# A change to a kernel

A Trainium2 kernel in raw Bass. Each change is traced through the code before it is run; then its result is given, and at the end why.

## The inputs

From the reference program:

~~~python
D_MODEL = 1024
BATCH = 1
SEQ = 1024
DEPTH = 2
HEAD_DIM = 64
N_HEADS_A = D_MODEL // (2 * HEAD_DIM)
N_HEADS_B = D_MODEL // (2 * HEAD_DIM)
WIDTH_A = N_HEADS_A * HEAD_DIM
WIDTH_B = N_HEADS_B * HEAD_DIM
MIX_WIDTH = WIDTH_A + WIDTH_B
IN_COLS_A = 4 * WIDTH_A
IN_COLS = IN_COLS_A + 3 * WIDTH_B
D_DECAY_LORA = 64
D_AAA_LORA = 64
D_GATE_LORA = 128
DILATED_PAIRS = ((128, 1), (512, 4), (2048, 16))
ROPE_THETA = 10000.0
N_FOURIER_GROUPS = 8
FOURIER_GROUP = D_MODEL // N_FOURIER_GROUPS
D_FF = ((8 * D_MODEL // 3 + 127) // 128) * 128
N_EVEN = (DEPTH + 1) // 2
N_ODD = DEPTH // 2
RMS_EPS = 1e-6
LNX_EPS = 64e-5
L2_EPS = 1e-12
NEG_BIG = -1e30
F32 = jnp.float32
kernel_name = 'hybrid_rwkv7_dilated_fnet_block'
_drawn_inputs = setup_inputs
def setup_inputs(seed: int = 0) -> dict:
    key = jax.random.key(seed)
    ks = jax.random.split(key, 26)
    nrm = lambda k, shape, s: jax.random.normal(k, shape, F32) * s
    ident3 = lambda k, C, n: jnp.broadcast_to(jnp.array([0.0, 1.0, 0.0], F32)[None, :, None], (n, 3, C)) + nrm(k, (n, 3, C), 0.2)
    return {
        'x': nrm(ks[0], (BATCH, SEQ, D_MODEL), 1.0),
        'c': nrm(ks[1], (BATCH, D_MODEL), 1.0),
        'ada_w': nrm(ks[2], (DEPTH, D_MODEL, 6 * D_MODEL), D_MODEL ** -0.5),
        'ada_b': nrm(ks[3], (DEPTH, 6 * D_MODEL), 0.02),
        'norm_g': 1.0 + nrm(ks[4], (DEPTH, 4, D_MODEL), 0.05),
        'mix_in': nrm(ks[5], (N_EVEN, D_MODEL, IN_COLS), D_MODEL ** -0.5),
        'mix_conv': ident3(ks[6], IN_COLS_A, N_EVEN),
        'rwkv_w0': jax.random.uniform(ks[7], (N_EVEN, 2, WIDTH_A), F32, -6.0, -1.0),
        'rwkv_w1': nrm(ks[8], (N_EVEN, 2, WIDTH_A, D_DECAY_LORA), WIDTH_A ** -0.5),
        'rwkv_w2': nrm(ks[9], (N_EVEN, 2, D_DECAY_LORA, WIDTH_A), 0.1 * D_DECAY_LORA ** -0.5),
        'rwkv_a0': nrm(ks[10], (N_EVEN, 2, WIDTH_A), 0.5),
        'rwkv_a1': nrm(ks[11], (N_EVEN, 2, WIDTH_A, D_AAA_LORA), WIDTH_A ** -0.5),
        'rwkv_a2': nrm(ks[12], (N_EVEN, 2, D_AAA_LORA, WIDTH_A), 0.5 * D_AAA_LORA ** -0.5),
        'rwkv_g1': nrm(ks[13], (N_EVEN, WIDTH_A, D_GATE_LORA), WIDTH_A ** -0.5),
        'rwkv_g2': nrm(ks[14], (N_EVEN, D_GATE_LORA, WIDTH_A), D_GATE_LORA ** -0.5),
        'rwkv_k_k': 0.85 + nrm(ks[15], (N_EVEN, WIDTH_A), 0.1),
        'rwkv_k_a': 1.0 + nrm(ks[16], (N_EVEN, WIDTH_A), 0.1),
        'rwkv_r_k': nrm(ks[17], (N_EVEN, N_HEADS_A, HEAD_DIM), 0.1),
        'rwkv_lnx_w': 1.0 + nrm(ks[18], (N_EVEN, WIDTH_A), 0.05),
        'rwkv_lnx_b': nrm(ks[19], (N_EVEN, WIDTH_A), 0.02),
        'mix_out': nrm(ks[20], (N_EVEN, MIX_WIDTH, D_MODEL), MIX_WIDTH ** -0.5),
        'fnet_w': nrm(ks[21], (N_ODD, D_MODEL, D_MODEL), D_MODEL ** -0.5),
        'ffn_up': nrm(ks[22], (DEPTH, D_MODEL, 2 * D_FF), D_MODEL ** -0.5),
        'ffn_conv': ident3(ks[23], 2 * D_FF, DEPTH),
        'ffn_down': nrm(ks[24], (DEPTH, D_FF, D_MODEL), D_FF ** -0.5),
    }
def setup_inputs(seed=0):
    import zlib
    import numpy as np
    out = dict(_drawn_inputs(seed))
    spreads = {}
    factors = {'rwkv_w1': 8.0, 'rwkv_w2': 8.0, 'rwkv_lnx_w': 5.297, 'rwkv_lnx_b': 29.067}
    for name, (base, spread) in spreads.items():
        noise = np.random.default_rng([zlib.crc32(name.encode()), seed]).standard_normal(out[name].shape)
        drawn = base * np.exp(spread * noise) if base else spread * noise
        out[name] = __import__('jax').numpy.asarray(drawn.astype(out[name].dtype))
    for name, factor in factors.items():
        out[name] = (out[name] * factor).astype(out[name].dtype)
    return out
~~~

## The kernel

This version passes the check below. Parts that the changes do not touch are left out, as marked.

~~~python
from contextlib import ExitStack
import math
import numpy as np
import concourse.bass as bass
from concourse import mybir
F32 = mybir.dt.float32
F32R = mybir.dt.float32r
U32 = mybir.dt.uint32
ALU = mybir.AluOpType
ACT = mybir.ActivationFunctionType
AX = mybir.AxisListType
P = 128
D = 1024
S = 1024
KT = D // P
TT = S // P
HALF = 512
HD = 64
NH = 8
WA = NH * HD
# ... lines 21 to 26 stand in the diff
DECAY = -math.exp(-0.5)
NEG_BIG = -1e30
class Scope:
    def __init__(self, nc, ctx, name):
        self.nc, self.ctx, self.name = nc, ctx, name
        self.sems = []
    def sb(self, name, shape, dt=F32):
        return self.ctx.enter_context(self.nc.sbuf_tensor(f"{self.name}_{name}", shape, dt))
    def ps(self, name, shape, dt=F32):
        return self.ctx.enter_context(self.nc.psum_tensor(f"{self.name}_{name}", shape, dt))
    def sem(self, name):
        self.sems.append(self.nc.alloc_semaphore(f"{self.name}_{name}"))
        return self.sems[-1]
# ... lines 40 to 45 left out
class Chain:
    def __init__(self, eng, sem):
        self.eng, self.sem, self.n, self.base = eng, sem, 0, 0
    def link(self, ins):
        self.n += 1
        ins.then_inc(self.sem, 1)
# ... lines 52 to 156 stand in the diff
        s = Scope(nc, ctx, name)
        x = s.sb("x", [P, TT, D])
        sq = s.sb("sq", [P, D])
        ss = s.sb("ss", [P, TT])
        ms = s.sb("ms", [P, TT])
# ... lines 162 to 168 left out
        ps = s.ps("ps", [P, 4, HALF])
# ... lines 170 to 174 left out
        link_sem = s.sem("link")
        block = s.block()
        steps = [(half, f) for half in range(2) for f in range(KT)]
        @block.sync
        def _(sp):
            for t in range(TT):
                sp.dma_start(x[:, t, :], x_src[t * P:(t + 1) * P, :]).then_inc(x_loaded[t], 16)
            sp.dma_start(g[:, :], norm_row.rearrange("(t p) -> p t", p=P), allow_slow_non_contiguous=True).then_inc(col_loaded, 16)
            sp.dma_start(shift[:, :], mod_row[at:at + D].rearrange("(t p) -> p t", p=P), allow_slow_non_contiguous=True).then_inc(col_loaded, 16)
            sp.dma_start(scale[:, :], mod_row[at + D:at + 2 * D].rearrange("(t p) -> p t", p=P), allow_slow_non_contiguous=True).then_inc(col_loaded, 16)
        @block.scalar
        def _(act):
# ... lines 187 to 191 left out
            for n, (half, f) in enumerate(steps):
                act.wait_ge(h32_done, n + 1)
                nc.scalar.activation(h_hi[:, f, half * HALF:(half + 1) * HALF], h32[:, n % 4, :], ACT.Copy).then_inc(hi_done, 1)
# ... lines 195 to 209 left out
        def _(dve):
            def low_part(n):
                half, f = steps[n]
# ... lines 213 to 217 left out
            nc.vector.scalar_tensor_tensor(gain[:, :], scale[:, :], 1.0, g[:, :], ALU.add, ALU.mult).then_inc(gain_done, 1)
            dve.wait_ge(gain_done, 1)
            dve.wait_ge(ss_done, TT)
            nc.vector.tensor_scalar(ms[:, :], ss[:, :], 1.0 / D, RMS_EPS, ALU.mult, ALU.add).then_inc(ms_done, 1)
            dve.wait_ge(rstd_done, 1)
            for t in range(TT):
                nc.vector.tensor_scalar(x[:, t, :], x[:, t, :], rstd[:, t:t + 1], None, ALU.mult).then_inc(xs_done, 1)
            for n, (half, f) in enumerate(steps):
# ... lines 226 to 231 left out
                nc.vector.tensor_scalar(h32[:, n % 4, :], ps[:, n % 4, :], gain[:, f:f + 1], shift[:, f:f + 1],
                                        ALU.mult, ALU.add).then_inc(h32_done, 1)
# ... lines 234 to 237 left out
        def _(pe):
            for n, (half, f) in enumerate(steps):
                pe.wait_ge(xs_done, 4 * (half + 1))
                if n >= 4:
                    pe.wait_ge(h32_done, n - 3)
                for t in range(4):
                    ins = nc.tensor.transpose(ps[:, n % 4, t * P:(t + 1) * P], x[:, 4 * half + t, f * P:(f + 1) * P], ident[:, :])
                ins.then_inc(turned, 1)
def split_products(nc, out, a_hi, a_lo, b_hi, b_lo, first, last):
# ... lines 247 to 253 stand in the diff
    with ExitStack() as ctx:
        s = Scope(nc, ctx, "qkv")
        R = 4
# ... lines 257 to 265 left out
        ps = s.ps("ps", [P, 4, WA])
        pt = s.ps("pt", [P, 2, WA])
        raw_loaded = [s.sem(f"raw_loaded{j}") for j in range(R)]
        tab_loaded, hi_done, lo_done = s.sem("tab_loaded"), s.sem("hi_done"), s.sem("lo_done")
# ... lines 270 to 278 stand in the diff
                cb, k = divmod(n, KT)
# ... lines 280 to 285 stand in the diff
                if cb >= 2:
                    act.wait_ge(mm_done, TT * (cb - 1))
                for k in range(KT):
                    n = cb * KT + k
                    act.wait_ge(raw_loaded[n % R], 16 * (n // R + 1))
                    nc.scalar.activation(w_hi[:, cb % 2, k, :], w_raw[:, n % R, :], ACT.Copy).then_inc(hi_done, 1)
            def stage_out(cb, t):
                n = cb * TT + t
                if n >= 2:
                    act.wait_ge(stored[n % 2], 16 * (n // 2))
                if cb < 2:
                    act.wait_ge(turned, n + 1)
                    nc.scalar.activation(stage[:, n % 2, :], pt[:, n % 2, :], ACT.Copy).then_inc(staged, 1)
                    act.wait_ge(staged, n + 1)
                    dst = qk_d[cb].rearrange("(f p) s -> p f s", p=P)[:, :, t * P:(t + 1) * P]
                    act.dma_start(dst, stage[:, n % 2, :].rearrange("p (f s) -> p f s", f=4)).then_inc(stored[n % 2], 16)
                else:
                    act.wait_ge(mm_done, n + 1)
# ... lines 304 to 318 stand in the diff
                for k in range(KT):
                    n = cb * KT + k
                    pool.wait_ge(hi_done, n + 1)
                    nc.gpsimd.tensor_tensor(w_lo[:, cb % 2, k, :], w_raw[:, n % R, :], w_hi[:, cb % 2, k, :].bitcast(F32),
                                            ALU.subtract).then_inc(lo_done, 1)
            for cb in range(NC):
# ... lines 325 to 330 stand in the diff
                    n = cb * TT + t
                    src = ps[:, n % 4, :].rearrange("p (h e) -> p h e", h=NH)
                    c = rc[:, n % 2, :].rearrange("p (h e) -> p h e", h=NH)
# ... lines 334 to 338 left out
                    nc.vector.tensor_tensor(c, src, cb_t, ALU.mult).then_inc(rc_done, 1)
                    nc.vector.tensor_tensor(z[:, :, 0:HD // 2], src[:, :, HD // 2:HD], lo_t, ALU.mult)
                    nc.vector.tensor_tensor(z[:, :, HD // 2:HD], src[:, :, 0:HD // 2], hi_t, ALU.mult).then_inc(rs_done, 1)
                    dve.wait_ge(rc_done, n + 1)
                    dve.wait_ge(rs_done, n + 1)
# ... lines 344 to 349 stand in the diff
                pe.wait_ge(rot_done, n + 1)
                if n >= 2:
                    pe.wait_ge(staged, n - 1)
# ... lines 353 to 355 left out
            for cb in range(NC):
                pe.wait_ge(lo_done, KT * (cb + 1))
                for t in range(TT):
                    n = cb * TT + t
# ... lines 360 to 364 left out
                    for k in range(KT):
                        ins = split_products(nc, ps[:, n % 4, :], h_hi[:, k, t * P:(t + 1) * P], h_lo[:, k, t * P:(t + 1) * P],
                                             w_hi[:, cb % 2, k, :], w_lo[:, cb % 2, k, :], k == 0, k == KT - 1)
# ... lines 368 to 373 stand in the diff
        s = Scope(nc, ctx, "cols")
        n_max = max(src.shape[0] for src, _ in groups)
        rows = s.sb("rows", [n_max, len(groups), P])
        ps = s.ps("ps", [P, len(groups), 64])
        loaded = [s.sem(f"loaded{i}") for i in range(len(groups))]
        turned, copied = s.sem("turned"), s.sem("copied")
        block = s.block()
        @block.sync
        def _(sp):
            for i, (src, _) in enumerate(groups):
                sp.dma_start(rows[0:src.shape[0], i, :], src).then_inc(loaded[i], 16)
        @block.tensor
        def _(pe):
            for i, (src, _) in enumerate(groups):
                n = src.shape[0]
                pe.wait_ge(loaded[i], 16)
                nc.tensor.transpose(ps[:, i, 0:n], rows[0:n, i, :], ident[0:n, 0:n]).then_inc(turned, 1)
        @block.vector
        def _(dve):
            dve.wait_ge(turned, len(groups))
            for i, (src, dst) in enumerate(groups):
                nc.vector.tensor_copy(dst, ps[:, i, 0:src.shape[0]]).then_inc(copied, 1)
            dve.wait_ge(copied, len(groups))
def make_constants(nc, consts):
    with ExitStack() as ctx:
# ... lines 399 to 401 left out
        ident, heads = consts["ident"], consts["heads"]
        block = s.block()
        @block.gpsimd
        def _(pool):
            nc.gpsimd.memset(ident[:, :], 0.0).then_inc(zeroed, 1)
            pool.wait_ge(zeroed, 1)
            nc.gpsimd.affine_select(out=ident[:, :], in_=ident[:, :], compare_op=ALU.not_equal, fill=1.0, base=0,
                                    pattern=[[-1, P]], channel_multiplier=1).then_inc(selected, 1)
        @block.vector
        def _(dve):
            nc.vector.memset(heads[:, :], 0.0).then_inc(heads_zeroed, 1)
            dve.wait_ge(heads_zeroed, 1)
# ... lines 414 to 420 stand in the diff
    with ExitStack() as ctx:
        s = Scope(nc, ctx, "za")
        w_raw = s.sb("w_raw", [P, B, KT, P])
# ... lines 424 to 426 left out
        ps = s.ps("ps", [P, 2, S])
        raw_loaded = [s.sem(f"raw_loaded{j}") for j in range(B)]
# ... lines 429 to 437 stand in the diff
                sp.wait_ge(conv_done, n + 3)
                sp.dma_start(z_d[bass.ds(n, 1)].rearrange("o p s -> p (o s)"), z[:, j % 2, :]).then_inc(stored[j % 2], 16)
            for j in range(2):
# ... lines 441 to 451 stand in the diff
                sp.wait_ge(stored[j], 16 + 16 * M // 2)
        @block.scalar
        def _(act):
            def split(i, j):
                act.wait_ge(raw_loaded[j], i * 16 + 16)
                act.wait_ge(mm_done, i * B + (j + 1))
                nc.scalar.activation(w_hi[:, j % 2], w_raw[:, j], ACT.Copy).then_inc(hi_done, 1)
            def middle(i, j):
                act.wait_ge(mm_done, i * B + (j + 3))
# ... lines 461 to 466 stand in the diff
                        split(i, j + 1)
# ... lines 468 to 477 stand in the diff
                for j in range(B):
                    pool.wait_ge(hi_done, i * B + (j + 1))
# ... lines 480 to 485 stand in the diff
                    dve.wait_ge(mid_done, i * B + (j + 1))
                    nc.vector.scalar_tensor_tensor(z[:, j % 2, 1:S], ps[:, j % 2, 0:S - 1], conv_cols[:, 0, bass.ds(i * B + j, 1)],
                                                   z[:, j % 2, 1:S], ALU.mult, ALU.add).then_inc(left_done, 1)
# ... lines 489 to 496 stand in the diff
                    pe.wait_ge(lo_done, i * B + (j + 1))
                    pe.wait_ge(conv_done, i * B + (j + 1))
                    for half in range(2):
                        span = slice(half * HALF, (half + 1) * HALF)
                        for k in range(KT):
# ... lines 502 to 507 stand in the diff
    NB = NH // HB
    NS = HB * TT
    OFF = S - P
    with ExitStack() as ctx:
# ... lines 512 to 519 left out
        sc = s.sb("sc", [P, 2, S])
# ... lines 521 to 530 left out
        stored = [s.sem(f"stored{j}") for j in range(2)]
        begun, settled, bias_loaded, hi_done, lo_done = s.sem("begun"), s.sem("settled"), s.sem("bias_loaded"), s.sem("hi_done"), s.sem("lo_done")
# ... lines 533 to 535 left out
        block = s.block()
        @block.sync
        def _(sp):
            sp.dma_start(bias[:, :], bias_table).then_inc(bias_loaded, 16)
            for j in range(2):
                sp.sem_inc(stored[j], 16)
            def load(i, j):
                h = i * HB + j
                for raw, at in ((q_raw, 0), (k_raw, 1)):
                    for rows in (slice(0, HD), slice(HD, P)):
                        sp.dma_start(raw[rows, j, :], qk_d[at].rearrange("(h e) s -> h e s", e=HD)[bass.ds(h, 1)].rearrange("o e s -> (o e) s")).then_inc(q_loaded[j], 16)
                sp.dma_start(v[:, j], v_d.rearrange("(t p) (h e) -> h p t e", p=P, e=HD)[bass.ds(h, 1)].rearrange("o p t e -> p (o t) e")).then_inc(q_loaded[j], 16)
            def store(i, j):
                sp.wait_ge(y_done, i * NS + (TT * (j + 1) + 2))
                sp.sem_inc(settled, 1)
                sp.dma_start(yb_d.rearrange("(t p) (h e) -> h p t e", p=P, e=HD)[bass.ds(i * HB + j, 1)].rearrange("o p t e -> p (o t) e"), y[:, j]).then_inc(stored[j], 16)
# ... lines 552 to 566 left out
        def _(pe):
# ... lines 568 to 596 left out
            def body(i, last):
# ... lines 598 to 622 left out
        def _(dve):
# ... lines 624 to 648 left out
            def body(i, last):
# ... lines 650 to 663 left out
        def _(act):
# ... lines 665 to 678 left out
            def body(i, last):
# ... lines 680 to 701 left out
def lora_hidden(nc, z_d, w1, a1, g1, tw, ta, tg):
    KU = WA // P
    with ExitStack() as ctx:
# ... lines 705 to 707 left out
        ps = s.ps("ps", [P, 3, S])
        u_loaded, w_loaded, mm_done, out_done = s.sem("u_loaded"), s.sem("w_loaded"), s.sem("mm_done"), s.sem("out_done")
        block = s.block()
        @block.sync
        def _(sp):
            for d in range(2):
                for i, net in enumerate((w1, a1)):
                    sp.dma_start(w[:, i, :, d * 64:(d + 1) * 64], net[0, d].rearrange("(t p) e -> p t e", p=P)).then_inc(w_loaded, 16)
            sp.dma_start(w[:, 2], g1[0].rearrange("(t p) e -> p t e", p=P)).then_inc(w_loaded, 16)
            sp.dma_start(u[:, :, :], z_d[3 * KU:4 * KU].rearrange("t p s -> p t s")).then_inc(u_loaded, 16)
# ... lines 718 to 728 left out
        def _(act):
            for i, (dst, f) in enumerate(((tw, ACT.Tanh), (ta, ACT.Copy), (tg, ACT.Sigmoid))):
                act.wait_ge(mm_done, i + 1)
                nc.scalar.activation(dst[:, :], ps[:, i, :], f).then_inc(out_done, 1)
            act.wait_ge(out_done, 3)
LEVELS = (2, 4, 8, 16, 32, 64)
ALPHA, RHO, NBETA, KAPPA, VAL = range(5)
def prepare_recurrence(nc, z_d, w2, a2, g2, consts, tw, ta, tg, ff, bon, gate, st_d):
    KU = WA // P
    NCH = S // P
    M = NCH // 2
# ... lines 740 to 743 left out
    with ExitStack() as ctx:
        s = Scope(nc, ctx, "rp")
        def pair(name, shape):
# ... lines 747 to 759 left out
        in_loaded, stored = ([s.sem(f"{n}{j}") for j in range(2)] for n in ("in_loaded", "stored"))
# ... lines 761 to 764 left out
        settled = s.sem("settled")
        block = s.block()
# ... lines 767 to 934 left out
def recurrence(nc, z_d, st_d, tab, consts, ff, ysum):
    KU = WA // P
    NCH = S // P
    M = NCH // 2
    ident = consts["ident"]
    with ExitStack() as ctx:
# ... lines 941 to 966 left out
        settled = s.sem("settled")
        def settle(eng):
            eng.sem_inc(settled, 1)
        block = s.block()
# ... lines 971 to 1003 left out
        def _(act):
# ... lines 1005 to 1007 left out
            with act.Fori(0, KU) as f:
                with act.Fori(0, M) as m:
# ... lines 1010 to 1025 left out
                    for g in range(2):
                        act.wait_ge(py_done[g], it + 1)
                        for hh in range(2):
                            src = pb[:, y_bank(g, hh), 0:2 * HD].rearrange("p (c e) -> p c e", c=2)
# ... lines 1030 to 1229 left out
def finish_recurrence(nc, consts, ysum, bon, gate, ya_d):
    KU = WA // P
    NCH = S // P
# ... lines 1233 to 1241 left out
        ps = s.ps("ps", [P, KU, S])
# ... lines 1243 to 1246 left out
        block = s.block()
# ... lines 1248 to 1254 left out
        def _(pool):
            nc.gpsimd.memset(eps[:, :], LNX_EPS).then_inc(eps_set, 1)
            for f in range(KU):
                pool.wait_ge(scaled, f + 1)
                nc.gpsimd.tensor_tensor(out[:, f, :], out[:, f, :], bon[:, f, :], ALU.add).then_inc(y_plus, 1)
# ... lines 1260 to 1300 left out
        def _(pe):
            for f in range(KU):
                pe.wait_ge(yn_done, f + 1)
                for c in range(NCH):
                    ins = nc.tensor.transpose(ps[:, f, c * P:(c + 1) * P], ysum[:, 0, f * NCH + c, :], ident[:, :])
                ins.then_inc(turned, 1)
        @block.sync
        def _(sp):
            for f in range(KU):
                sp.wait_ge(y_out, f + 1)
                sp.dma_start(ya_d[f * P:(f + 1) * P, :], out[:, f, :]).then_inc(stored, 16)
            sp.wait_ge(stored, 16 * KU)
def gather_mixed(nc, ya_d, yb_d, consts, y_hi, y_lo):
    ident = consts["ident"]
    KU = WA // P
    with ExitStack() as ctx:
# ... lines 1317 to 1320 left out
        ps = s.ps("ps", [P, 4, HALF])
        a_loaded, b_loaded, turned, copied, hi_done, lo_done = (s.sem(n) for n in (
            "a_loaded", "b_loaded", "turned", "copied", "hi_done", "lo_done"))
        block = s.block()
        @block.sync
        def _(sp):
            sp.dma_start(yb[:, :, :], yb_d.rearrange("(t p) n -> p t n", p=P)).then_inc(b_loaded, 16)
            sp.dma_start(ya[:, :, :], ya_d.rearrange("(t p) s -> p t s", p=P)).then_inc(a_loaded, 16)
        @block.tensor
        def _(pe):
            pe.wait_ge(b_loaded, 16)
            for n in range(2 * KU):
                f, half = divmod(n, 2)
# ... lines 1334 to 1339 left out
        def _(dve):
            for n in range(2 * KU):
                f, half = divmod(n, 2)
                dve.wait_ge(turned, n + 1)
                nc.vector.tensor_copy(y32[:, f, half * HALF:(half + 1) * HALF], ps[:, n % 4, :]).then_inc(copied, 1)
        @block.scalar
        def _(act):
            act.wait_ge(a_loaded, 16)
            for f in range(KU):
                nc.scalar.activation(y_hi[:, f, :], ya[:, f, :], ACT.Copy).then_inc(hi_done, 1)
            for f in range(KU):
                act.wait_ge(copied, 2 * f + 2)
                nc.scalar.activation(y_hi[:, KU + f, :], y32[:, f, :], ACT.Copy).then_inc(hi_done, 1)
        @block.gpsimd
        def _(pool):
            for f in range(2 * KU):
                pool.wait_ge(hi_done, f + 1)
                src = ya[:, f, :] if f < KU else y32[:, f - KU, :]
                nc.gpsimd.tensor_tensor(y_lo[:, f, :], src, y_hi[:, f, :].bitcast(F32), ALU.subtract).then_inc(lo_done, 1)
def output_product(nc, name, w_rows, a_hi, a_lo, y):
    w_v = w_rows.rearrange("(t p) n -> t p n", p=P)
    with ExitStack() as ctx:
# ... lines 1362 to 1365 left out
        ps = s.ps("ps", [P, 4, HALF])
        raw_loaded = [s.sem(f"raw_loaded{j}") for j in range(3)]
        hi_done, lo_done, mm_done, y_done = s.sem("hi_done"), s.sem("lo_done"), s.sem("mm_done"), s.sem("y_done")
        block = s.block()
        @block.sync
        def _(sp):
            for k in range(KT):
                if k >= 3:
                    sp.wait_ge(lo_done, k - 2)
                sp.dma_start(w_raw[:, k % 3, :], w_v[k]).then_inc(raw_loaded[k % 3], 16)
        @block.scalar
        def _(act):
            for k in range(KT):
                act.wait_ge(raw_loaded[k % 3], 16 * (k // 3 + 1))
                nc.scalar.activation(w_hi[:, k, :], w_raw[:, k % 3, :], ACT.Copy).then_inc(hi_done, 1)
        @block.gpsimd
        def _(pool):
            for k in range(KT):
                pool.wait_ge(hi_done, k + 1)
                nc.gpsimd.tensor_tensor(w_lo[:, k, :], w_raw[:, k % 3, :], w_hi[:, k, :].bitcast(F32), ALU.subtract).then_inc(lo_done, 1)
        @block.vector
        def _(dve):
            for n in range(2 * TT):
                t, half = divmod(n, 2)
                dve.wait_ge(mm_done, n + 1)
                nc.vector.tensor_copy(y[:, t, half * HALF:(half + 1) * HALF], ps[:, n % 4, :]).then_inc(y_done, 1)
        @block.tensor
        def _(pe):
            for n in range(2 * TT):
                t, half = divmod(n, 2)
# ... lines 1396 to 1404 left out
def residual(nc, name, y, x_src, gate_row, norm_row, x_dst):
    with ExitStack() as ctx:
# ... lines 1407 to 1412 left out
        ms = s.sb("ms", [P, TT])
# ... lines 1414 to 1416 left out
        row_loaded, gain_done, half_done, ss_done, ms_done, rstd_done, scaled, even_done, odd_done, stored = (s.sem(n) for n in (
            "row_loaded", "gain_done", "half_done", "ss_done", "ms_done", "rstd_done", "scaled", "even_done", "odd_done", "stored"))
        block = s.block()
# ... lines 1420 to 1430 left out
        def _(act):
            for t in range(TT):
                if t:
                    act.wait_ge(ss_done, t)
                nc.scalar.activation(sq[:, :], y[:, t, :], ACT.Square, accum_out=ss[:, t:t + 1]).then_inc(ss_done, 1)
# ... lines 1436 to 1463 left out
def conv_glu(nc, name, l, up_w, down_w, conv_cols, h_hi, h_lo, y):
# ... lines 1465 to 1467 left out
    with ExitStack() as ctx:
# ... lines 1469 to 1486 left out
        block = s.block()
# ... lines 1488 to 1573 left out
        def _(dve):
# ... lines 1575 to 1586 left out
            def add_share(g):
                for n in range(2 * TT):
                    t, half = divmod(n, 2)
                    dst = y[:, t, half * HALF:(half + 1) * HALF]
# ... lines 1591 to 1610 left out
        def _(pe):
# ... lines 1612 to 1620 left out
            def share(g):
                pe.wait_ge(dlo_done, g * 2 + 2)
                pe.wait_ge(alo_done, g * 2 + 4)
                for n in range(2 * TT):
                    t, half = divmod(n, 2)
# ... lines 1626 to 1642 left out
def fourier(nc, tab, h_hi, h_lo):
    GR = KT
    H = S // 2
    with ExitStack() as ctx:
# ... lines 1647 to 1665 left out
        block = s.block()
# ... lines 1667 to 1677 left out
        def _(act):
# ... lines 1679 to 1687 left out
            def split_uv(g):
                for q in range(TT // 2):
                    act.wait_ge(uv_mm, g * (TT // 2) + q + 1)
                    dst = uv_hi[:, g % 2, 2 * q:2 * q + 2].rearrange("p t a e -> p (t a e)")
# ... lines 1692 to 1784 left out
def tables():
    half = HD // 2
# ... lines 1787 to 1792 left out
    row, col = np.arange(P)[:, None], np.arange(P)[None, :]
    pred, first, level = [], [], []
    for g in range(2):
        before = (row < col) if g == 0 else (row > col)
        upto = before | (row == col)
        pred.append(np.concatenate([before, upto, before, upto], 1))
        pair = (row // 2 == col // 2)
# ... lines 1800 to 1820 left out
def glu_layer(nc, l, a, mod, consts, x_src, x_dst, y):
    with ExitStack() as ctx:
        hs = Scope(nc, ctx, f"g{l}")
        h_hi, h_lo = hs.sb("hi", [P, KT, S], F32R), hs.sb("lo", [P, KT, S], F32R)
        norm_to_features(nc, f"ng{l}", x_src, a["norm_g"][l, 2], mod[l], 3 * D, consts, h_hi, h_lo)
        conv_glu(nc, f"cg{l}", l, a["ffn_up"][l], a["ffn_down"][l], consts["conv_f"][:, l], h_hi, h_lo, y)
    residual(nc, f"rg{l}", y, x_src, mod[l, 5 * D:6 * D], a["norm_g"][l, 3], x_dst)
def build(nc, a, tab, out, dbg=()):
    scr = {n: nc.dram_tensor(f"scr_{n}", shape, F32, kind="ExternalOutput" if n in dbg else "Internal").ap()
           for n, shape in SCRATCH.items()}
    x0 = a["x"][0]
    with ExitStack() as ctx:
        top = Scope(nc, ctx, "top")
        consts = {
            "ident": top.sb("ident", [P, P]),
            "heads": top.sb("heads", [P, P]),
# ... lines 1837 to 1842 stand in the diff
        for l in range(2):
            for w in range(3):
                groups.append((a["ffn_conv"][l, w].rearrange("(m p) -> m p", p=P), consts["conv_f"][:, l, w, :]))
        vecs = [a["rwkv_w0"][0, 0], a["rwkv_w0"][0, 1], a["rwkv_a0"][0, 0], a["rwkv_a0"][0, 1], a["rwkv_k_k"][0], a["rwkv_k_a"][0],
                a["rwkv_r_k"][0].rearrange("h e -> (h e)"), a["rwkv_lnx_w"][0], a["rwkv_lnx_b"][0]]
# ... lines 1848 to 1860 stand in the diff
            rs = Scope(nc, rctx, "lt")
            tw, ta, tg = (rs.sb(n, [P, S]) for n in ("tw", "ta", "tg"))
            lora_hidden(nc, scr["z"], a["rwkv_w1"], a["rwkv_a1"], a["rwkv_g1"], tw, ta, tg)
            ff = rs.sb("ff", [P, 2, (WA // P) * (S // P)])
            bon, gate_a = rs.sb("bon", [P, WA // P, S]), rs.sb("gate", [P, WA // P, S])
            prepare_recurrence(nc, scr["z"], a["rwkv_w2"], a["rwkv_a2"], a["rwkv_g2"], consts, tw, ta, tg, ff, bon, gate_a, scr["st"])
            ysum = rs.sb("ysum", [P, 2, (WA // P) * (S // P), P])
            recurrence(nc, scr["z"], scr["st"], tab, consts, ff, ysum)
            finish_recurrence(nc, consts, ysum, bon, gate_a, scr["ya"])
        mod = scr["mod"]
        def gate(l, i):
            return mod[l, i * D:(i + 1) * D]
        with ExitStack() as yctx:
            y = Scope(nc, yctx, "y0").sb("y", [P, TT, D])
# ... lines 1875 to 1881 left out
        with ExitStack() as hctx:
            hs = Scope(nc, hctx, "f1")
            h_hi, h_lo = hs.sb("hi", [P, KT, S], F32R), hs.sb("lo", [P, KT, S], F32R)
# ... lines 1885 to 1906 left out
~~~

## The check

Each version is built for the chip and then run in the instruction-level simulator with its race detector on. The run must end, and the outputs must be finite and agree with the reference within bounds. A version can fail by a data race, a semaphore race, a deadlock, NaN or inf, wrong values, a read of memory that it has not written, or a refusal by the build. The simulator fills memory that was never written with NaN and refuses most reads of bytes that still belong to an earlier tile.

## Change 1, to the kernel above

~~~diff
--- before.py
+++ after.py
@@ -21,6 +21,7 @@
 DFF = ((8 * D // 3 + 127) // 128) * 128
 FT = DFF // P
 CHUNK = 512
+HEAD = 4
 RMS_EPS = 1e-6
 LNX_EPS = 64e-5
 L2_EPS = 1e-12
@@ -52,105 +53,103 @@
         self.eng.wait_ge(self.sem, self.base + self.n)
     def turn(self, i, steps):
         self.base, self.n = i * steps, 0
-def modulation(nc, c, ada_w, ada_b, mod_d):
-    L = ada_w.shape[0]
-    per = 6 * D // CHUNK
-    R = 4
+def modulation_head(nc, c, ada_w, ada_b, mod_d, consts):
+    R = HEAD
+    silu, ones = consts["silu"], consts["ones"]
     with ExitStack() as ctx:
         s = Scope(nc, ctx, "mod")
         w = s.sb("w", [P, R, KT, CHUNK])
         acc = s.sb("acc", [P, R, CHUNK])
         ccol = s.sb("ccol", [P, KT])
         sig = s.sb("sig", [P, KT])
-        sc = s.sb("sc", [P, KT])
-        brow = s.sb("brow", [1, R, CHUNK])
+        bpad = s.sb("bpad", [P, R, CHUNK])
         row = s.sb("row", [1, R, CHUNK])
-        ones = s.sb("ones", [P, 1])
         ps = s.ps("ps", [P, R, CHUNK])
-        c_loaded, sig_done, sc_done, ones_done = s.sem("c_loaded"), s.sem("sig_done"), s.sem("sc_done"), s.sem("ones_done")
+        c_loaded, sig_done, silu_done, pad_clear, b_loaded = (s.sem(n) for n in ("c_loaded", "sig_done", "silu_done", "pad_clear", "b_loaded"))
         w_loaded = [s.sem(f"w_loaded{j}") for j in range(R)]
-        b_loaded = [s.sem(f"b_loaded{j}") for j in range(R)]
-        row_stored = [s.sem(f"row_stored{j}") for j in range(R)]
-        acc_done, sum_done, row_done, link = s.sem("acc_done"), s.sem("sum_done"), s.sem("row_done"), s.sem("link")
-        settled = s.sem("settled")
+        acc_done, sum_done, row_done, row_stored, link = (s.sem(n) for n in ("acc_done", "sum_done", "row_done", "row_stored", "link"))
         block = s.block()
-        NB = per // R
-        def chunk(vector, e):
-            return vector.rearrange("(e n) -> e n", n=CHUNK)[bass.ds(e, 1)]
         @block.sync
         def _(sp):
             sp.dma_start(ccol[:, :], c.rearrange("o (t p) -> p (o t)", p=P), allow_slow_non_contiguous=True).then_inc(c_loaded, 16)
-            for l in range(L):
-                with sp.Fori(0, NB) as i:
-                    for j in range(R):
-                        n = l * per + i * R + j
-                        sp.wait_ge(acc_done, n + 1)
-                        sp.sem_inc(settled, 1)
-                        src = ada_w[l].rearrange("(t p) (e n) -> e p t n", p=P, n=CHUNK)[bass.ds(i * R + j, 1)]
-                        sp.dma_start(w[:, j], src.rearrange("o p t n -> p (o t) n")).then_inc(w_loaded[j], 16)
-        @block.gpsimd
-        def _(pool):
-            for l in range(L):
-                with pool.Fori(0, NB) as i:
-                    for j in range(R):
-                        pool.wait_ge(sum_done, l * per + i * R + (j + 1))
-                        pool.dma_start(brow[:, j, :], chunk(ada_b[l], i * R + j)).then_inc(b_loaded[j], 16)
+            for j in range(R):
+                src = ada_w[0].rearrange("(t p) (e n) -> e p t n", p=P, n=CHUNK)[j]
+                for half in range(2):
+                    k = slice(half * KT // 2, (half + 1) * KT // 2)
+                    sp.dma_start(w[:, j, k], src[:, k]).then_inc(w_loaded[j], 16)
+                if j == 0:
+                    sp.wait_ge(pad_clear, 2)
+                    sp.dma_start(bpad[0:1, :, :], ada_b[0, 0:R * CHUNK].rearrange("(o e n) -> o e n", o=1, n=CHUNK)).then_inc(b_loaded, 16)
         @block.scalar
         def _(act):
             act.wait_ge(c_loaded, 16)
             nc.scalar.activation(sig[:, :], ccol[:, :], ACT.Sigmoid).then_inc(sig_done, 1)
             for j in range(R):
-                act.sem_inc(row_stored[j], 16)
-            act.sem_inc(row_done, R)
-            for l in range(L):
-                with act.Fori(0, NB) as i:
-                    for j in range(R):
-                        n = l * per + i * R + j
-                        act.wait_ge(sum_done, n + (R + 1))
-                        act.wait_ge(row_stored[j], (i + l * NB) * 16 + 16)
-                        nc.scalar.activation(row[:, j, :], ps[0:1, j, :], ACT.Copy).then_inc(row_done, 1)
-                        act.wait_ge(row_done, n + (R + 1))
-                        act.dma_start(chunk(mod_d[l], i * R + j), row[:, j, :]).then_inc(row_stored[j], 16)
-            for j in range(R):
-                act.wait_ge(row_stored[j], 16 + 16 * L * NB)
+                act.wait_ge(sum_done, j + 1)
+                nc.scalar.activation(row[:, j, :], ps[0:1, j, :], ACT.Copy).then_inc(row_done, 1)
+                act.wait_ge(row_done, j + 1)
+                act.dma_start(mod_d[0, j * CHUNK:(j + 1) * CHUNK].rearrange("(o n) -> o n", o=1), row[:, j, :]).then_inc(row_stored, 16)
+            act.wait_ge(row_stored, 16 * R)
         @block.vector
         def _(dve):
             V = nc.vector
-            V.memset(ones[:, :], 1.0).then_inc(ones_done, 1)
+            V.memset(bpad[:, :, :], 0.0).then_inc(pad_clear, 1)
+            V.memset(ones[:, :], 1.0).then_inc(pad_clear, 1)
             dve.wait_ge(sig_done, 1)
-            V.tensor_tensor(sc[:, :], ccol[:, :], sig[:, :], ALU.mult).then_inc(sc_done, 1)
-            dve.wait_ge(sc_done, 1)
-            dve.sem_inc(acc_done, R)
-            links = 2 * (KT - 1)
-            for l in range(L):
-                with dve.Fori(0, NB) as i:
-                    body = i + l * NB
-                    for pair in range(R // 2):
-                        for t in range(KT):
-                            for q in range(2):
-                                j = pair * 2 + q
-                                if t == 0:
-                                    dve.wait_ge(w_loaded[j], body * 16 + 16)
-                                    dve.wait_ge(sum_done, body * R + (j + 1))
-                                    ins = V.tensor_scalar(acc[:, j, :], w[:, j, 0, :], sc[:, 0:1], None, ALU.mult)
-                                else:
-                                    dve.wait_ge(link, body * (R // 2 * links) + (pair * links + 2 * t + q - 1))
-                                    ins = V.scalar_tensor_tensor(acc[:, j, :], w[:, j, t, :], sc[:, t:t + 1], acc[:, j, :],
-                                                                 ALU.mult, ALU.add)
-                                ins.then_inc(link if t < KT - 1 else acc_done, 1)
+            V.tensor_tensor(silu[:, :], ccol[:, :], sig[:, :], ALU.mult).then_inc(silu_done, 1)
+            dve.wait_ge(silu_done, 1)
+            dve.wait_ge(b_loaded, 16)
+            for pair in range(R // 2):
+                for k in range(KT):
+                    for q in range(2):
+                        j = pair * 2 + q
+                        if k % (KT // 2) == 0:
+                            dve.wait_ge(w_loaded[j], 16 * (k // (KT // 2) + 1))
+                        if k:
+                            dve.wait_ge(link, (pair * KT + k - 1) * 2 + q + 1)
+                        ins = V.scalar_tensor_tensor(acc[:, j, :], w[:, j, k, :], silu[:, k:k + 1], acc[:, j, :] if k else bpad[:, j, :],
+                                                     ALU.mult, ALU.add)
+                        ins.then_inc(link, 1)
+                        if k == KT - 1:
+                            dve.wait_ge(link, (pair * KT + k) * 2 + q + 1)
+                            dve.sem_inc(acc_done, 1)
         @block.tensor
         def _(pe):
-            pe.wait_ge(ones_done, 1)
-            pe.sem_inc(sum_done, R)
-            for l in range(L):
-                with pe.Fori(0, NB) as i:
-                    for j in range(R):
-                        n = l * per + i * R + j
-                        pe.wait_ge(acc_done, n + (R + 1))
-                        pe.wait_ge(b_loaded[j], (i + l * NB) * 16 + 16)
-                        pe.wait_ge(row_done, n + 1)
-                        nc.tensor.matmul(ps[0:1, j, :], ones[:, :], acc[:, j, :], start=True, stop=False)
-                        nc.tensor.matmul(ps[0:1, j, :], ones[0:1, :], brow[:, j, :], start=False, stop=True).then_inc(sum_done, 1)
+            pe.wait_ge(pad_clear, 2)
+            for j in range(R):
+                pe.wait_ge(acc_done, j + 1)
+                nc.tensor.matmul(ps[0:1, j, :], ones[:, :], acc[:, j, :], start=True, stop=True).then_inc(sum_done, 1)
+class ModulationStream:
+    def __init__(self, nc, s, slots, consts):
+        self.nc, self.slots = nc, slots
+        self.silu, self.ones = consts["silu"], consts["ones"]
+        self.w, self.bpad, self.acc = s.sb("mw", [P, slots, KT, CHUNK]), s.sb("mb", [P, slots, CHUNK]), s.sb("macc", [P, slots, CHUNK])
+        self.row = s.sb("mrow", [1, slots, CHUNK])
+        self.ps = s.ps("mps", [P, 2, CHUNK])
+        self.pad_clear, self.link, self.acc_done, self.sum_done, self.row_done = (s.sem(n) for n in (
+            "m_clear", "m_link", "m_acc", "m_sum", "m_row"))
+        self.loaded = [s.sem(f"m_loaded{j}") for j in range(slots)]
+        self.stored = [s.sem(f"m_stored{j}") for j in range(slots)]
+    def load(self, sp, w_src, b_src, slot):
+        sp.dma_start(self.w[:, slot], w_src).then_inc(self.loaded[slot], 16)
+        sp.dma_start(self.bpad[0:1, slot, :], b_src).then_inc(self.loaded[slot], 16)
+    def clear(self):
+        self.nc.vector.memset(self.bpad[:, :, :], 0.0).then_inc(self.pad_clear, 1)
+    def add_row(self, dve, chunk, slot, k):
+        if k:
+            dve.wait_ge(self.link, chunk * KT + k)
+        ins = self.nc.vector.scalar_tensor_tensor(self.acc[:, slot, :], self.w[:, slot, k, :], self.silu[:, k:k + 1],
+                                                  self.acc[:, slot, :] if k else self.bpad[:, slot, :], ALU.mult, ALU.add)
+        ins.then_inc(self.link, 1)
+        if k == KT - 1:
+            dve.wait_ge(self.link, chunk * KT + KT)
+            dve.sem_inc(self.acc_done, 1)
+    def add_up(self, bank, slot):
+        self.nc.tensor.matmul(self.ps[0:1, bank, :], self.ones[:, :], self.acc[:, slot, :], start=True, stop=True).then_inc(self.sum_done, 1)
+    def copy_row(self, bank, slot):
+        self.nc.scalar.activation(self.row[:, slot, :], self.ps[0:1, bank, :], ACT.Copy).then_inc(self.row_done, 1)
+    def store(self, act, dst, slot):
+        act.dma_start(dst, self.row[:, slot, :]).then_inc(self.stored[slot], 16)
 def norm_to_features(nc, name, x_src, norm_row, mod_row, at, consts, h_hi, h_lo):
     ident = consts["ident"]
     with ExitStack() as ctx:
@@ -247,7 +246,7 @@
     nc.tensor.matmul(out, a_hi, b_hi, start=first, stop=False)
     nc.tensor.matmul(out, a_hi, b_lo, start=False, stop=False)
     return nc.tensor.matmul(out, a_lo, b_hi, start=False, stop=last)
-def project_qkv(nc, mix_in, h_hi, h_lo, consts, rope_cos, rope_sin, qk_d, v_d):
+def project_qkv(nc, mix_in, h_hi, h_lo, consts, rope_cos, rope_sin, qk_d, v_d, ada_w, ada_b, mod_d):
     ident = consts["ident"]
     NC = 3
     w_v = mix_in[0].rearrange("(t p) n -> t p n", p=P)
@@ -270,9 +269,21 @@
         mm_done, rc_done, rs_done, rot_done = s.sem("mm_done"), s.sem("rc_done"), s.sem("rs_done"), s.sem("rot_done")
         turned, staged = s.sem("turned"), s.sem("staged")
         stored = [s.sem(f"stored{j}") for j in range(2)]
+        ms = ModulationStream(nc, s, 2, consts)
+        CM = 6 * D // CHUNK - HEAD
         block = s.block()
+        def summed_at(c):
+            return 4 + 3 * c if c < 5 else 18 + 2 * (c - 5)
         @block.sync
         def _(sp):
+            def load_chunk(c):
+                if c < 2:
+                    sp.wait_ge(ms.pad_clear, 1)
+                else:
+                    sp.wait_ge(ms.acc_done, c - 1)
+                e = HEAD + c
+                ms.load(sp, ada_w[0].rearrange("(t p) (e n) -> e p t n", p=P, n=CHUNK)[e],
+                        ada_b[0, e * CHUNK:(e + 1) * CHUNK].rearrange("(o n) -> o n", o=1), c % 2)
             sp.dma_start(cos[:, :, :], rope_cos.rearrange("(t p) e -> p t e", p=P)).then_inc(tab_loaded, 16)
             sp.dma_start(sin[:, :, :], rope_sin.rearrange("(t p) e -> p t e", p=P)).then_inc(tab_loaded, 16)
             for n in range(NC * KT):
@@ -280,6 +291,11 @@
                 if n >= R:
                     sp.wait_ge(lo_done, n - R + 1)
                 sp.dma_start(w_raw[:, n % R, :], w_v[k, :, 4 * WA + cb * WA:4 * WA + (cb + 1) * WA]).then_inc(raw_loaded[n % R], 16)
+                if n == 2 * KT - 1:
+                    for c in range(4):
+                        load_chunk(c)
+            for c in range(4, CM):
+                load_chunk(c)
         @block.scalar
         def _(act):
             def split(cb):
@@ -304,15 +320,27 @@
                     nc.scalar.activation(stage[:, n % 2, :], ps[:, n % 4, :], ACT.Copy).then_inc(staged, 1)
                     act.wait_ge(staged, n + 1)
                     act.dma_start(v_d[t * P:(t + 1) * P, :], stage[:, n % 2, :]).then_inc(stored[n % 2], 16)
+            def chunk_out(c):
+                e = HEAD + c
+                act.wait_ge(ms.sum_done, c + 1)
+                if c >= 2:
+                    act.wait_ge(ms.stored[c % 2], 16 * (c // 2))
+                ms.copy_row(c % 2, c % 2)
+                act.wait_ge(ms.row_done, c + 1)
+                ms.store(act, mod_d[0, e * CHUNK:(e + 1) * CHUNK].rearrange("(o n) -> o n", o=1), c % 2)
             split(0)
             split(1)
             for cb in range(NC):
                 for t in range(TT):
                     stage_out(cb, t)
+                    for c in range(CM):
+                        if summed_at(c) == cb * TT + t:
+                            chunk_out(c)
                 if cb + 2 < NC:
                     split(cb + 2)
             for j in range(2):
                 act.wait_ge(stored[j], 16 * NC * TT // 2)
+                act.wait_ge(ms.stored[j], 16 * CM // 2)
         @block.gpsimd
         def _(pool):
             def split(cb):
@@ -325,6 +353,13 @@
                 split(cb)
         @block.vector
         def _(dve):
+            def chunk_rows(c):
+                dve.wait_ge(ms.loaded[c % 2], 32 * (c // 2 + 1))
+                if c >= 2:
+                    dve.wait_ge(ms.sum_done, c - 1)
+                for k in range(KT):
+                    ms.add_row(dve, c, c % 2, k)
+            ms.clear()
             dve.wait_ge(tab_loaded, 32)
             for cb in range(2):
                 for t in range(TT):
@@ -344,6 +379,11 @@
                     if n >= 2:
                         dve.wait_ge(turned, n - 1)
                     nc.vector.tensor_tensor(rot[:, n % 2, :], rc[:, n % 2, :], rs[:, n % 2, :], ALU.add).then_inc(rot_done, 1)
+                    for c in range(5):
+                        if summed_at(c) - 2 == n:
+                            chunk_rows(c)
+            for c in range(5, CM):
+                chunk_rows(c)
         @block.tensor
         def _(pe):
             def turn(n):
@@ -368,6 +408,12 @@
                     ins.then_inc(mm_done, 1)
                     if 1 <= n <= 2 * TT:
                         turn(n - 1)
+                    for c in range(CM):
+                        if summed_at(c) == n:
+                            pe.wait_ge(ms.acc_done, c + 1)
+                            if c >= 2:
+                                pe.wait_ge(ms.row_done, c - 1)
+                            ms.add_up(c % 2, c % 2)
 def load_columns(nc, groups, consts):
     ident = consts["ident"]
     with ExitStack() as ctx:
@@ -414,7 +460,7 @@
             nc.vector.memset(heads[0:HD, 0:HD], 1.0)
             nc.vector.memset(heads[HD:P, HD:P], 1.0).then_inc(heads_set, 1)
             dve.wait_ge(heads_set, 1)
-def project_convolved(nc, mix_in, conv_cols, h_hi, h_lo, z_d):
+def project_convolved(nc, mix_in, conv_cols, h_hi, h_lo, z_d, ada_w, ada_b, mod_d, consts):
     M = 4 * WA // P
     B = 4
     w_v = mix_in[0].rearrange("(t p) (m c) -> m p t c", p=P, c=P)
@@ -429,9 +475,14 @@
         stored = [s.sem(f"stored{j}") for j in range(2)]
         hi_done, lo_done, mm_done = s.sem("hi_done"), s.sem("lo_done"), s.sem("mm_done")
         mid_done, left_done, conv_done = s.sem("mid_done"), s.sem("left_done"), s.sem("conv_done")
+        CI = 6 * D // CHUNK * B // M
+        ms = ModulationStream(nc, s, CI, consts)
         block = s.block()
         @block.sync
         def _(sp):
+            def load_chunk(e, r):
+                ms.load(sp, ada_w[1].rearrange("(t p) (e n) -> e p t n", p=P, n=CHUNK)[bass.ds(e, 1)].rearrange("o p t n -> p (o t) n"),
+                        ada_b[1].rearrange("(e n) -> e n", n=CHUNK)[bass.ds(e, 1)], r)
             def load(n, j):
                 sp.dma_start(w_raw[:, j], w_v[bass.ds(n, 1)].rearrange("o p t c -> p (o t) c")).then_inc(raw_loaded[j], 16)
             def store(n, j):
@@ -441,11 +492,17 @@
                 sp.sem_inc(stored[j], 16)
             for j in range(B):
                 load(j, j)
+            sp.wait_ge(ms.pad_clear, 1)
+            for r in range(CI):
+                load_chunk(r, r)
             with sp.Fori(0, M // B - 1) as i:
                 for j in range(B):
                     store(i * B + j, j)
                     sp.wait_ge(lo_done, i * B + (j + 1))
                     load(i * B + (j + B), j)
+                    if j:
+                        sp.wait_ge(ms.acc_done, i * CI + j)
+                        load_chunk(i * CI + (CI + j - 1), j - 1)
             for j in range(B):
                 store(M - B + j, j)
             for j in range(2):
@@ -461,6 +518,12 @@
                 act.wait_ge(stored[j % 2], i * (16 * B // 2) + 16 * (j // 2) + 16)
                 nc.scalar.activation(z[:, j % 2, :], ps[:, j % 2, :], ACT.Copy,
                                      scale=conv_cols[:, 1, bass.ds(i * B + j, 1)]).then_inc(mid_done, 1)
+            def chunk_out(i, r):
+                act.wait_ge(ms.sum_done, i * CI + (r + 1 + CI))
+                act.wait_ge(ms.stored[r], i * 16 + 16)
+                ms.copy_row(r % 2, r)
+                act.wait_ge(ms.row_done, i * CI + (r + 2))
+                ms.store(act, mod_d[1].rearrange("(e n) -> e n", n=CHUNK)[bass.ds(i * CI + r, 1)], r)
             def turn(i, last):
                 for j in range(B):
                     if j + 1 < B:
@@ -468,10 +531,18 @@
                     elif not last:
                         split(i + 1, 0)
                     middle(i, j)
+                    if j >= 2:
+                        chunk_out(i, j - 2)
+                chunk_out(i, CI - 1)
+            for r in range(CI):
+                act.sem_inc(ms.stored[r], 16)
+            act.sem_inc(ms.row_done, 1)
             split(0, 0)
             with act.Fori(0, M // B - 1) as i:
                 turn(i, False)
             turn(M // B - 1, True)
+            for r in range(CI):
+                act.wait_ge(ms.stored[r], 16 + 16 * M // B)
         @block.gpsimd
         def _(pool):
             with pool.Fori(0, M // B) as i:
@@ -480,6 +551,7 @@
                     nc.gpsimd.tensor_tensor(w_lo[:, j % 2], w_raw[:, j], w_hi[:, j % 2].bitcast(F32), ALU.subtract).then_inc(lo_done, 1)
         @block.vector
         def _(dve):
+            ms.clear()
             dve.sem_inc(conv_done, 2)
             with dve.Fori(0, M // B) as i:
                 for j in range(B):
@@ -489,8 +561,18 @@
                     dve.wait_ge(left_done, i * B + (j + 1))
                     nc.vector.scalar_tensor_tensor(z[:, j % 2, 0:S - 1], ps[:, j % 2, 1:S], conv_cols[:, 2, bass.ds(i * B + j, 1)],
                                                    z[:, j % 2, 0:S - 1], ALU.mult, ALU.add).then_inc(conv_done, 1)
+                    if j < CI:
+                        dve.wait_ge(ms.loaded[j], i * 32 + 32)
+                        dve.wait_ge(ms.sum_done, i * CI + (j + 1))
+                        for k in range(KT):
+                            ms.add_row(dve, i * CI + j, j, k)
         @block.tensor
         def _(pe):
+            def add_up(i, r):
+                pe.wait_ge(ms.acc_done, i * CI + (r + 1))
+                pe.wait_ge(ms.row_done, i * CI + (1, 1, 2)[r])
+                ms.add_up(r % 2, r)
+            pe.sem_inc(ms.sum_done, CI)
             pe.sem_inc(mm_done, 2)
             with pe.Fori(0, M // B) as i:
                 for j in range(B):
@@ -502,6 +584,8 @@
                             ins = split_products(nc, ps[:, j % 2, span], w_hi[:, j % 2, k, :], w_lo[:, j % 2, k, :],
                                                  h_hi[:, k, span], h_lo[:, k, span], k == 0, k == KT - 1)
                     ins.then_inc(mm_done, 1)
+                    if j >= 1:
+                        add_up(i, j - 1)
 def dilated_attention(nc, qk_d, v_d, bias_table, consts, yb_d):
     ident = consts["ident"]
     HB = 2
@@ -1837,6 +1921,8 @@
             "conv_a": top.sb("conv_a", [P, 3, 4 * WA // P]),
             "conv_f": top.sb("conv_f", [P, 2, 3, 2 * FT]),
             "vec": top.sb("vec", [P, 9, 4]),
+            "silu": top.sb("silu", [P, KT]),
+            "ones": top.sb("ones", [P, 1]),
         }
         make_constants(nc, consts)
         groups = [(a["mix_conv"][0].rearrange("w (m p) -> (w m) p", p=P), consts["conv_a"][:, :, :].rearrange("p w m -> p (w m)"))]
@@ -1848,13 +1934,14 @@
         for i, v in enumerate(vecs):
             groups.append((v.rearrange("(m p) -> m p", p=P), consts["vec"][:, i, :]))
         load_columns(nc, groups, consts)
-        modulation(nc, a["c"], a["ada_w"], a["ada_b"], scr["mod"])
+        modulation_head(nc, a["c"], a["ada_w"], a["ada_b"], scr["mod"], consts)
         with ExitStack() as hctx:
             hs = Scope(nc, hctx, "h0")
             h_hi, h_lo = hs.sb("hi", [P, KT, S], F32R), hs.sb("lo", [P, KT, S], F32R)
             norm_to_features(nc, "n0", x0, a["norm_g"][0, 0], scr["mod"][0], 0, consts, h_hi, h_lo)
-            project_qkv(nc, a["mix_in"], h_hi, h_lo, consts, tab["rope_cos"], tab["rope_sin"], scr["qk"], scr["v"])
-            project_convolved(nc, a["mix_in"], consts["conv_a"], h_hi, h_lo, scr["z"])
+            project_qkv(nc, a["mix_in"], h_hi, h_lo, consts, tab["rope_cos"], tab["rope_sin"], scr["qk"], scr["v"],
+                        a["ada_w"], a["ada_b"], scr["mod"])
+            project_convolved(nc, a["mix_in"], consts["conv_a"], h_hi, h_lo, scr["z"], a["ada_w"], a["ada_b"], scr["mod"], consts)
         with ExitStack() as actx:
             dilated_attention(nc, scr["qk"], scr["v"], tab["att_bias"], consts, scr["yb"])
         with ExitStack() as rctx:
~~~

### Trace

**Step 1. The diff in order.**
- `HEAD = 4` is new.
- `modulation` becomes `modulation_head`. It computes only layer 0, chunks 0 to 3, with `w`, `acc`, `bpad`, `row`, a four-bank `ps`, per-chunk `w_loaded[j]`, and one `b_loaded`, `link` and `row_stored`. `silu` and `ones` live in `consts`.
- `ModulationStream` is new: `mw`, `mb`, `macc`, `mrow`, two PSUM banks, `m_*` semaphores.
- `project_qkv` gains eight chunks of layer 0 on two slots, across sync, scalar, vector and tensor.
- `project_convolved` gains twelve chunks of layer 1 on three slots, inside its loops.
- `build` adds `silu` and `ones` and passes the new arguments.

**Step 2. Coverage of `mod_d`.** The head writes columns 0 to 2047 of row 0. The first norm reads `mod_row[at:at + D]` and `mod_row[at + D:at + 2 * D]` with at = 0, the same 2048 columns, and `act.wait_ge(row_stored, 16 * R)` covers all four stores. `CM` = 12 - 4 = 8 gives chunks 4 to 11. `CI` = 12 * 4 // 16 = 3, and four trips give chunks 0 to 11 of row 1. All 24 chunks are written.

**Step 3. Head: the weight loads.** For each j, sync issues two DMAs back to back: `sp.dma_start(w[:, j, k], src[:, k]).then_inc(w_loaded[j], 16)`, for k 0:4 and then 4:8. No wait stands between the two. For j = 0 the `pad_clear` wait comes after both.

The vector side waits `dve.wait_ge(w_loaded[j], 16 * (k // (KT // 2) + 1))`. At k = 0 this is 16; at k = 4 it is 32. Is a count of 16 proof that the first half landed? Both DMAs can be in flight, and each adds its sixteen in single steps as engines finish. The first could stand at 10 and the second at 6, and the wait at 16 passes while six engines' shares of `w[:, j, 0:4]` are outstanding. The Trainium skill's DMA page describes this arithmetic for two DMAs in flight on one semaphore, and says that completion is not FIFO per issuing engine.

Could another wait order it? `sig_done`, `silu_done` and `b_loaded` precede the first read. `b_loaded` belongs to a different DMA on the same queue, and its count does not prove that all of `w[:, 0]` has landed. For j = 1, 2 and 3 no further wait stands either. The wait for 32 is sound, but it comes after rows 0 to 3 were read. The suspicion stands: the wait at 16 can be met by increments of either DMA.

**Step 4. Do other waits share that shape?** `ms.load` also puts two DMAs on `loaded[slot]`, but the readers wait for `32 * (c // 2 + 1)` and `i * 32 + 32`, totals of both. The next load of a slot follows `acc_done` of the chunk that consumed it: chunk c waits `acc_done, c - 1`, so chunk c - 2 has finished, and it waited for its own 32. These are sound. `row_stored` is waited on only at its total, 64.

**Step 5. Head: the rest.** `bpad` is cleared before the bias DMA through `pad_clear` 2, and `b_loaded` precedes its reads. The link numbers run (pair, k, q): at pair 0, k = 1, q = 0 the wait is 1, the first instruction. At pair 1, k = 0 nothing needs one. At pair 1, k = 7, q = 1 the wait before the read is (8 + 6) * 2 + 2 = 30, and the completion wait is 32. Each `acc_done` increment follows the completion wait of its chunk. The tensor engine uses four separate banks, and scalar reads bank j after `sum_done` j + 1. `ones` is written before `pad_clear` 2.

**Step 6. qkv: order and deadlock.** `summed_at` gives 4, 7, 10, 13, 16, 18, 20, 22. Vector does chunks 0 to 4 at n = 2, 5, 8, 11, 14, then 5 to 7 at the end.

Sync reaches the first four loads after raw n = 15, which needs `lo_done` 12; both first splits supply that without the stream. Load 3 needs `acc_done` 2, made at vector n = 5. Raw loads for the third block follow, and scalar wants them only after `stage_out(0, 7)`.

In the middle, tensor at n = 10 waits `acc_done` 3 (vector n = 8) and `row_done` 1 (scalar after stage 4). Vector's chunk 2 waits `sum_done` 1, made at tensor n = 4. At the end, chunk 7 waits `sum_done` 6, made at n = 18, and tensor n = 22 waits `acc_done` 8 and `row_done` 6, scalar at n = 18. No cycle appears. Final stores are four per slot, and 16 * 8 // 2 = 64.

**Step 7. Convolved: counts.** Initial increments put `sum_done` at 3 and `row_done` at 1. Chunk n's vector wait of n + 1 means chunks up to n - 3 are summed, so its `macc` slot is free. Tensor waits `row_done` 3i + 1, 3i + 1 and 3i + 2. Bank 0 at r = 0 needs chunk 3i - 1 copied, which is 3i + 1; at r = 2 it needs chunk 3i copied, which is 3i + 2; bank 1 is more than covered.

Sync loads chunk 3i + 3 + j - 1 into slot j - 1 after `acc_done` 3i + j. At i = 0, j = 1 that is chunk 3 after chunk 0. At i = 2, j = 3 it is chunk 11. On the last trip scalar makes chunk_out 0 after middle 2, before tensor's r = 2 needs it. Stores end at 16 + 64 = 80, as waited.

**Step 8. Space and operands.** PSUM is 4 + 2 + 2 = 8 banks in qkv and 4 + 2 in convolved. In qkv, the printed uses put h at 64 KiB, raw 8, w_hi and w_lo 64, rotation and stage buffers about 16, tables at most 4, and the stream 32 + 4 + 4 + 4 = 44. That is 204800 bytes; top constants add about 2452, giving 207252 against about 208 KiB. Lines 257 to 265 are left out, so this is an estimate. The vector operands start at partition 0, and matmul and copy rows use legal memories.

**Step 9. Weighing.** The only fault found is the half-load wait of Step 3. It sits in the first consumer block, on every j, before any later stage runs. It could also be named a data race on `w`, but its cause is a count at 16 that two unordered DMAs can fill, which is the semaphore class. The forecast is a semaphore race on `w_loaded[j]`; the main doubt is whether the detector orders DMAs of one queue.

Verdict before the run: it fails with a semaphore race (chance of passing: 12 in 100).

### Result

The version failed with a semaphore race.

~~~text
SemaphoreRace: DVE (I-234) waits for semaphore $105 mod_w_loaded0 >= 16, which can be met by SP (I-194) (incremented it to 16) and also by SP (I-195) (incremented it to 32): on hardware the wait may pass after either.
~~~

## Trying a fix

Step 3 found this fault: `mod_w_loaded0` is `w_loaded[0]`, I-194 and I-195 are SP's two half loads of slot 0, and I-234 is the DVE wait for 16 at k = 0. Each half needs a semaphore of its own, on all four slots.

~~~diff
--- before.py
+++ after.py
@@ -67,5 +67,5 @@
         ps = s.ps("ps", [P, R, CHUNK])
         c_loaded, sig_done, silu_done, pad_clear, b_loaded = (s.sem(n) for n in ("c_loaded", "sig_done", "silu_done", "pad_clear", "b_loaded"))
-        w_loaded = [s.sem(f"w_loaded{j}") for j in range(R)]
+        w_loaded = [s.sem(f"w_loaded{j}") for j in range(2 * R)]
         acc_done, sum_done, row_done, row_stored, link = (s.sem(n) for n in ("acc_done", "sum_done", "row_done", "row_stored", "link"))
         block = s.block()
@@ -77,5 +77,5 @@
                 for half in range(2):
                     k = slice(half * KT // 2, (half + 1) * KT // 2)
-                    sp.dma_start(w[:, j, k], src[:, k]).then_inc(w_loaded[j], 16)
+                    sp.dma_start(w[:, j, k], src[:, k]).then_inc(w_loaded[2 * j + half], 16)
                 if j == 0:
                     sp.wait_ge(pad_clear, 2)
@@ -105,5 +105,5 @@
                         j = pair * 2 + q
                         if k % (KT // 2) == 0:
-                            dve.wait_ge(w_loaded[j], 16 * (k // (KT // 2) + 1))
+                            dve.wait_ge(w_loaded[2 * j + k // (KT // 2)], 16)
                         if k:
                             dve.wait_ge(link, (pair * KT + k - 1) * 2 + q + 1)
~~~

Each of the eight semaphores now receives one DMA's sixteen, so a wait for 16 can be met only by the half that is read next: k = 0 takes index 2j and k = 4 takes 2j + 1. The head allocates 18 semaphores, and the old `modulation` allocated 21, so the count is a small risk. The larger doubt is a later fault in the new streams, which the first run never reached, or the tight SBUF total in `project_qkv`. Chance of passing: 83 in 100.

The patched version passed the check.

The run confirms that one semaphore per half closes the race, and that the rest of the change passes the check; the patched version was not run on a chip. The patch cures the fault: each wait for 16 has one DMA behind it. It gives up nothing of the change, since the early start on the first half and both loads in flight remain, and it costs four more semaphores. No other printed place needs mending.

## Why change 1 failed

The deciding rule is on the DMA page of the Trainium skill: two DMAs in flight must not share a semaphore when an intermediate total is waited on, because completion is not FIFO per issuing engine. The second half's increments were ordered neither after the wait nor after the increments that it counted.

Before the change each chunk's weights came in one DMA, and `sp.wait_ge(acc_done, n + 1)` held back the next load of the slot.

The page reports stale words from this arithmetic on trn2, so a chip could multiply weights that have not yet arrived; that harm is not run for this kernel.

The trace in hindsight. Step 3 decided it, and its finding holds. The result settles the doubt in Step 9 for this wait: the checker does not take the shared SP queue as an order between the increments of these two half loads. The patched version also shows that the qkv and convolved schedules of Steps 6 and 7, which the repair leaves unchanged, pass in the simulator. The space figure of Step 8 was an estimate, since lines 257 to 265 are left out; the patched version shows only that the build fits.

To carry over. When one load is split into several DMAs so that work can start early, check that each part has its own semaphore, that the wait is for the total of all parts, or that a later part is issued only after the earlier parts have landed; while several parts are in flight, a partial count on a shared semaphore does not say which part landed.
